# Rebalancing the FFN-phase normalisation and final-norm square sums between the Vector, Scalar and GpSimd engines

A Trainium2 kernel in raw Bass, reviewed for correctness before it was run.

## The reference

~~~python
import jax, jax.numpy as jnp
from jax import lax
import numpy as np
D_MODEL = 1024
BATCH = 1
SEQ = 512
DEPTH = 1
DEC_BATCH = 1
DEC_SEQ = 64
PAST_LEN = 256
CHUNK = 64
Q_BLOCK = 128
N_MEM = 256
FOX_HEADS = 8
FOX_HEAD_DIM = 64
FOX_WIDTH = FOX_HEADS * FOX_HEAD_DIM
MLA_HEADS = 8
MLA_NOPE_DIM = 64
MLA_ROPE_DIM = 32
MLA_V_DIM = 64
MLA_WIDTH = MLA_HEADS * MLA_V_DIM
MLA_Q_RANK = 384
MLA_KV_RANK = 256
MIX_WIDTH = FOX_WIDTH + MLA_WIDTH
MEM_HEADS = 4
MEM_HEAD_DIM = 128
MEM_WIDTH = MEM_HEADS * MEM_HEAD_DIM
D_FF = -(-8 * D_MODEL // (3 * 256)) * 256
ROPE_THETA = 10000.0
RMS_EPS = 1e-6
FORGET_BIAS_INIT = 3.0
FOX_SCALE = FOX_HEAD_DIM ** -0.5
MLA_SCALE = (MLA_NOPE_DIM + MLA_ROPE_DIM) ** -0.5
MEM_SCALE = MEM_HEAD_DIM ** -0.5
IN_SPLITS = (FOX_WIDTH, FOX_WIDTH, FOX_WIDTH, FOX_HEADS, MLA_Q_RANK, MLA_KV_RANK, MLA_ROPE_DIM)
IN_WIDTH = 3 * FOX_WIDTH + FOX_HEADS + MLA_Q_RANK + MLA_KV_RANK + MLA_ROPE_DIM
kernel_name = "hybrid_fox_mla_streaming_step"
def rms_norm(x, g):
    xf = x.astype(jnp.float32)
    y = xf * lax.rsqrt(jnp.mean(xf * xf, axis=-1, keepdims=True) + RMS_EPS)
    return (y * g.astype(jnp.float32)).astype(x.dtype)
def rope_tables(pos):
    half = MLA_ROPE_DIM // 2
    inv = ROPE_THETA ** (-jnp.arange(half, dtype=jnp.float32) / half)
    ang = pos.astype(jnp.float32)[:, None] * inv[None, :]
    return jnp.cos(ang), jnp.sin(ang)
def apply_rope(x, cos, sin):
    xf = x.astype(jnp.float32)
    x1, x2 = jnp.split(xf, 2, axis=-1)
    return jnp.concatenate([x1 * cos - x2 * sin, x2 * cos + x1 * sin], axis=-1).astype(x.dtype)
def attend(q, k, v, q_pos, k_pos, scale, unit, q_bias=None, k_bias=None):
    s = jnp.einsum("bqhd,bkhd->bhqk", q, k).astype(jnp.float32) * scale
    if q_bias is not None:
        s = s + jnp.swapaxes(q_bias, 1, 2)[..., :, None] - jnp.swapaxes(k_bias, 1, 2)[..., None, :]
    visible = (k_pos[None, :] // unit) <= (q_pos[:, None] // unit)
    s = jnp.where(visible, s, -jnp.inf)
    p = jax.nn.softmax(s, axis=-1).astype(v.dtype)
    return jnp.einsum("bhqk,bkhd->bqhd", p, v)
def attend_blocks(q, k, v, q_pos, k_pos, scale, unit, q_bias=None, k_bias=None):
    B, T, H, dk = q.shape
    nb = T // Q_BLOCK
    qb = jnp.swapaxes(q.reshape(B, nb, Q_BLOCK, H, dk), 0, 1)
    pb = q_pos.reshape(nb, Q_BLOCK)
    if q_bias is None:
        out = lax.map(lambda a: attend(a[0], k, v, a[1], k_pos, scale, unit), (qb, pb))
    else:
        bb = jnp.swapaxes(q_bias.reshape(B, nb, Q_BLOCK, H), 0, 1)
        out = lax.map(lambda a: attend(a[0], k, v, a[1], k_pos, scale, unit, a[2], k_bias), (qb, pb, bb))
    return jnp.swapaxes(out, 0, 1).reshape(B, T, H, v.shape[-1])
def project_mixers(h, pos, w_in, b_f, g_cq, w_uq, g_ckv):
    B, T, _ = h.shape
    z = h @ w_in
    offs = np.cumsum(IN_SPLITS)[:-1].tolist()
    q_f, k_f, v_f, f_logit, c_q, c_kv, k_r = jnp.split(z, offs, axis=-1)
    fox_q = q_f.reshape(B, T, FOX_HEADS, FOX_HEAD_DIM)
    fox_k = k_f.reshape(B, T, FOX_HEADS, FOX_HEAD_DIM)
    fox_v = v_f.reshape(B, T, FOX_HEADS, FOX_HEAD_DIM)
    logf = jax.nn.log_sigmoid((f_logit + b_f).astype(jnp.float32))
    cos, sin = rope_tables(pos)
    q_m = (rms_norm(c_q, g_cq) @ w_uq).reshape(B, T, MLA_HEADS, MLA_NOPE_DIM + MLA_ROPE_DIM)
    q_nope, q_rope = jnp.split(q_m, [MLA_NOPE_DIM], axis=-1)
    mla_q = jnp.concatenate([q_nope, apply_rope(q_rope, cos[:, None, :], sin[:, None, :])], axis=-1)
    ckv = rms_norm(c_kv, g_ckv)
    kr = apply_rope(k_r, cos, sin)
    return fox_q, fox_k, fox_v, logf, mla_q, ckv, kr
def mla_keys_values(ckv, kr, w_ukv):
    B, S, _ = ckv.shape
    kv = (ckv @ w_ukv).reshape(B, S, MLA_HEADS, MLA_NOPE_DIM + MLA_V_DIM)
    k_nope, v = jnp.split(kv, [MLA_NOPE_DIM], axis=-1)
    k = jnp.concatenate([k_nope, jnp.broadcast_to(kr[:, :, None, :], (B, S, MLA_HEADS, MLA_ROPE_DIM))], axis=-1)
    return k, v
def memory_kv(mem, g_mem_src, w_mk, w_mv):
    B, M, _ = mem.shape
    m = rms_norm(mem, g_mem_src)
    return ((m @ w_mk).reshape(B, M, MEM_HEADS, MEM_HEAD_DIM),
            (m @ w_mv).reshape(B, M, MEM_HEADS, MEM_HEAD_DIM))
def trunk_layer(x, pos, mem_k, mem_v, past, w):
    (g_mix, w_in, b_f, g_cq, w_uq, g_ckv, w_ukv, g_fox_out, g_mla_out, w_o,
     g_mem, w_mq, w_mo, g_ffn, w_gate, w_up, w_down) = w
    B, T, _ = x.shape
    h = rms_norm(x, g_mix)
    fox_q, fox_k, fox_v, logf, mla_q, ckv, kr = project_mixers(h, pos, w_in, b_f, g_cq, w_uq, g_ckv)
    if past is None:
        cum = jnp.cumsum(logf, axis=1)
        fox_o = attend_blocks(fox_q, fox_k, fox_v, pos, pos, FOX_SCALE, 1, cum, cum)
        mk, mv = mla_keys_values(ckv, kr, w_ukv)
        mla_o = attend_blocks(mla_q, mk, mv, pos, pos, MLA_SCALE, CHUNK)
    else:
        c_fk, c_fv, c_lf, c_ckv, c_kr = past
        P = c_fk.shape[1]
        k_pos = jnp.arange(P + T, dtype=jnp.int32)
        cum = jnp.cumsum(jnp.concatenate([c_lf.astype(jnp.float32), logf], axis=1), axis=1)
        fox_o = attend(fox_q, jnp.concatenate([c_fk, fox_k], axis=1), jnp.concatenate([c_fv, fox_v], axis=1),
                       pos, k_pos, FOX_SCALE, 1, cum[:, P:], cum)
        mk, mv = mla_keys_values(jnp.concatenate([c_ckv, ckv], axis=1), jnp.concatenate([c_kr, kr], axis=1), w_ukv)
        mla_o = attend(mla_q, mk, mv, pos, k_pos, MLA_SCALE, CHUNK)
    mixed = jnp.concatenate([rms_norm(fox_o.reshape(B, T, FOX_WIDTH), g_fox_out),
                             rms_norm(mla_o.reshape(B, T, MLA_WIDTH), g_mla_out)], axis=-1)
    x = x + mixed @ w_o
    q = (rms_norm(x, g_mem) @ w_mq).reshape(B, T, MEM_HEADS, MEM_HEAD_DIM)
    s = jnp.einsum("bqhd,bmhd->bhqm", q, mem_k).astype(jnp.float32) * MEM_SCALE
    p = jax.nn.softmax(s, axis=-1).astype(mem_v.dtype)
    o = jnp.einsum("bhqm,bmhd->bqhd", p, mem_v).reshape(B, T, MEM_WIDTH)
    x = x + o @ w_mo
    hf = rms_norm(x, g_ffn)
    x = x + (jax.nn.silu(hf @ w_gate) * (hf @ w_up)) @ w_down
    return x, (fox_k, fox_v, logf, ckv, kr)
def setup_inputs(seed: int = 0) -> dict:
    key = jax.random.key(seed)
    ks = iter(jax.random.split(key, 40))
    f32 = jnp.float32
    def nrm(shape, scale=1.0):
        return jax.random.normal(next(ks), shape, f32) * scale
    def gain(n):
        return 1.0 + nrm((DEPTH, n), 0.02)
    L = DEPTH
    return {
        "x_prompt": nrm((BATCH, SEQ, D_MODEL)),
        "x_sample": nrm((DEC_BATCH, DEC_SEQ, D_MODEL)),
        "mem_prompt": nrm((BATCH, N_MEM, D_MODEL)),
        "cache_fox_k": nrm((L, DEC_BATCH, PAST_LEN, FOX_HEADS, FOX_HEAD_DIM)),
        "cache_fox_v": nrm((L, DEC_BATCH, PAST_LEN, FOX_HEADS, FOX_HEAD_DIM)),
        "cache_fox_logf": jax.nn.log_sigmoid(FORGET_BIAS_INIT + nrm((L, DEC_BATCH, PAST_LEN, FOX_HEADS))),
        "cache_mla_ckv": nrm((L, DEC_BATCH, PAST_LEN, MLA_KV_RANK)),
        "cache_mla_kr": nrm((L, DEC_BATCH, PAST_LEN, MLA_ROPE_DIM)),
        "cache_mem_k": nrm((L, DEC_BATCH, N_MEM, MEM_HEADS, MEM_HEAD_DIM)),
        "cache_mem_v": nrm((L, DEC_BATCH, N_MEM, MEM_HEADS, MEM_HEAD_DIM)),
        "g_mix": gain(D_MODEL),
        "w_in": nrm((L, D_MODEL, IN_WIDTH), D_MODEL ** -0.5),
        "b_f": FORGET_BIAS_INIT + nrm((L, FOX_HEADS), 0.1),
        "g_cq": gain(MLA_Q_RANK),
        "w_uq": nrm((L, MLA_Q_RANK, MLA_HEADS * (MLA_NOPE_DIM + MLA_ROPE_DIM)), MLA_Q_RANK ** -0.5),
        "g_ckv": gain(MLA_KV_RANK),
        "w_ukv": nrm((L, MLA_KV_RANK, MLA_HEADS * (MLA_NOPE_DIM + MLA_V_DIM)), MLA_KV_RANK ** -0.5),
        "g_fox_out": gain(FOX_WIDTH),
        "g_mla_out": gain(MLA_WIDTH),
        "w_o": nrm((L, MIX_WIDTH, D_MODEL), MIX_WIDTH ** -0.5),
        "g_mem_src": gain(D_MODEL),
        "w_mk": nrm((L, D_MODEL, MEM_WIDTH), D_MODEL ** -0.5),
        "w_mv": nrm((L, D_MODEL, MEM_WIDTH), D_MODEL ** -0.5),
        "g_mem": gain(D_MODEL),
        "w_mq": nrm((L, D_MODEL, MEM_WIDTH), D_MODEL ** -0.5),
        "w_mo": nrm((L, MEM_WIDTH, D_MODEL), MEM_WIDTH ** -0.5),
        "g_ffn": gain(D_MODEL),
        "w_gate": nrm((L, D_MODEL, D_FF), D_MODEL ** -0.5),
        "w_up": nrm((L, D_MODEL, D_FF), D_MODEL ** -0.5),
        "w_down": nrm((L, D_FF, D_MODEL), D_FF ** -0.5),
        "g_final": 1.0 + nrm((D_MODEL,), 0.02),
    }
def reference(x_prompt, x_sample, mem_prompt, cache_fox_k, cache_fox_v, cache_fox_logf,
              cache_mla_ckv, cache_mla_kr, cache_mem_k, cache_mem_v,
              g_mix, w_in, b_f, g_cq, w_uq, g_ckv, w_ukv, g_fox_out, g_mla_out, w_o,
              g_mem_src, w_mk, w_mv, g_mem, w_mq, w_mo, g_ffn, w_gate, w_up, w_down, g_final):
    t_p = x_prompt.shape[1]
    t_s = x_sample.shape[1]
    past_len = cache_fox_k.shape[2]
    pos_p = jnp.arange(t_p, dtype=jnp.int32)
    pos_s = past_len + jnp.arange(t_s, dtype=jnp.int32)
    xp, xs = x_prompt, x_sample
    rows_p, rows_s, mem_p = [], [], []
    for l in range(DEPTH):
        w = (g_mix[l], w_in[l], b_f[l], g_cq[l], w_uq[l], g_ckv[l], w_ukv[l], g_fox_out[l], g_mla_out[l], w_o[l],
             g_mem[l], w_mq[l], w_mo[l], g_ffn[l], w_gate[l], w_up[l], w_down[l])
        mk_p, mv_p = memory_kv(mem_prompt, g_mem_src[l], w_mk[l], w_mv[l])
        xp, rp = trunk_layer(xp, pos_p, mk_p, mv_p, None, w)
        past = (cache_fox_k[l], cache_fox_v[l], cache_fox_logf[l], cache_mla_ckv[l], cache_mla_kr[l])
        xs, rs = trunk_layer(xs, pos_s, cache_mem_k[l], cache_mem_v[l], past, w)
        rows_p.append(rp)
        rows_s.append(rs)
        mem_p.append((mk_p, mv_p))
    y_prompt = rms_norm(xp, g_final)
    y_sample = rms_norm(xs, g_final)
    p_fox_k = jnp.stack([r[0] for r in rows_p])
    p_fox_v = jnp.stack([r[1] for r in rows_p])
    p_fox_logf = jnp.stack([r[2] for r in rows_p])
    p_mla_ckv = jnp.stack([r[3] for r in rows_p])
    p_mla_kr = jnp.stack([r[4] for r in rows_p])
    p_mem_k = jnp.stack([m[0] for m in mem_p])
    p_mem_v = jnp.stack([m[1] for m in mem_p])
    s_fox_k = jnp.stack([r[0] for r in rows_s])
    s_fox_v = jnp.stack([r[1] for r in rows_s])
    s_fox_logf = jnp.stack([r[2] for r in rows_s])
    s_mla_ckv = jnp.stack([r[3] for r in rows_s])
    s_mla_kr = jnp.stack([r[4] for r in rows_s])
    return (y_prompt, y_sample, p_fox_k, p_fox_v, p_fox_logf, p_mla_ckv, p_mla_kr, p_mem_k, p_mem_v,
            s_fox_k, s_fox_v, s_fox_logf, s_mla_ckv, s_mla_kr)
_drawn_inputs = setup_inputs
def setup_inputs(seed=0):
    import zlib
    import numpy as np
    out = dict(_drawn_inputs(seed))
    spreads = {}
    factors = {'g_cq': 5.288,
     'g_ckv': 3.034,
     'g_fox_out': 5.478,
     'g_mla_out': 5.395,
     'g_mem_src': 2.948,
     'g_mem': 8.0,
     'g_ffn': 5.029,
     'g_final': 7.551,
     'cache_mla_ckv': 8.0,
     'cache_mla_kr': 4.365}
    for name, (base, spread) in spreads.items():
        noise = np.random.default_rng([zlib.crc32(name.encode()), seed]).standard_normal(out[name].shape)
        drawn = base * np.exp(spread * noise) if base else spread * noise
        out[name] = __import__('jax').numpy.asarray(drawn.astype(out[name].dtype))
    for name, factor in factors.items():
        out[name] = (out[name] * factor).astype(out[name].dtype)
    return out
~~~

## The kernel before

This version passed the check below.

Parts that the change does not touch are left out, as marked.

~~~python
from contextlib import ExitStack
import numpy as np
import concourse.bass as bass
from concourse import mybir
F32 = mybir.dt.float32
F32R = mybir.dt.float32r
BF16 = mybir.dt.bfloat16
ALU = mybir.AluOpType
ACT = mybir.ActivationFunctionType
AX = mybir.AxisListType.X
D = 1024
TP, TS = 512, 64
T = TP + TS
HT = T // 2
PAST = 256
NK = TP + PAST + TS
HK = NK // 2
H, HD = 8, 64
QR, KVR, RD = 384, 256, 32
NM, MH, MD = 256, 4, 128
FF = 2816
KT = D // 128
FT = FF // 128
TT = 5
WB = 1024
FOX_SCALE = HD ** -0.5
MLA_SCALE = (HD + RD) ** -0.5
MEM_SCALE = MD ** -0.5
EPS = 1e-6
BIG = 3.0e38
MASKED = -1.0e30
B_G, B_CQ2, B_CKV, B_V, B_QK = 0, 4, 5, 7, 11
B_UQ = (19, 21, 22, 24)
B_KV = (20, 23)
B_WOF, B_MK, B_WOM, B_MV, B_MQ = (25, 26, 28, 30), (27, 29, 31, 33), (32, 34, 36, 38), (35, 37, 39, 41), (40, 42, 43, 44)
B_MO = 45
B_FRONT = 49
BLOCK_COLS = [768 if b < 4 or b in B_UQ else 1024 for b in range(B_FRONT)]
BLOCK_AT = [sum(BLOCK_COLS[:b]) for b in range(B_FRONT + 1)]
DOWN_K = (8, 8, 6)
TICKS = 80
LAST = 96
QK_AT = (1, 3, 5, 7, 10, 12, 15, 17, 20, 22)
UQ_AT = (25, 34, 38, 48, 50, 56, 64, 70)
KP_AT = (30, 40, 54, 60)
V_AT = ((27, 32, 33, 42, 43, 44, 45), (52, 53, 58, 62, 63, 66, 67))
RB_AT = (23, 28, 36, 46, 68, 74, 80, 86)
FC_AT = 59
FR_AT = 72
WO_AT = (76, 78, 82, 84, 88, 90, 92, 94)
CHUNKS = sorted([t + k for t in UQ_AT + KP_AT + RB_AT + WO_AT + (FR_AT,) for k in (0, 1)]
# ... lines 52 to 55 left out
FILLER_END = {14: QK_AT[1], 15: QK_AT[3], 16: QK_AT[5], 17: QK_AT[7], 18: QK_AT[9], 19: UQ_AT[1] + 1, 20: V_AT[0][6], 21: UQ_AT[3] + 1, 22: UQ_AT[5] + 1, 23: V_AT[1][6],
              24: UQ_AT[7] + 1, 25: WO_AT[1] + 1, 26: WO_AT[3] + 1, 28: WO_AT[5] + 1, 30: WO_AT[7] + 1}
G_MIX, G_CQ, G_CKV, G_OUT, G_MEM, G_FFN, G_FIN, G_SRC, G_BF = 0, 8, 11, 13, 21, 29, 37, 45, 53
C_GAIN, C_ID, C_TABQ, C_TABK, C_MASK = 0, 64, 192, 192 + T, 192 + 2 * T
C_END = C_MASK + 256
S_EPS, S_RCM, S_RC2, S_T10, S_F10, S_NMAX, S_SUM, S_RI, S_COL, S_RCC, S_MCOL, S_MRC = (
    0, 1, 6, 11, 21, 31, 36, (56, 80), 66, 71, 76, 78)
S_LSD, S_LRC = S_SUM, S_SUM + 10
def tok(tt):
    return 128 if tt < 4 else TS
def build(nc, i_, o_, cum_dram):
# ... lines 67 to 187 left out
    with ExitStack() as ctx:
        ps = ctx.enter_context(nc.psum_tensor("ps", [128, 8, 512], F32))
        flat = ps[:, :, :].rearrange("p a b -> p (a b)")
        def sem(name):
            return ctx.enter_context(nc.semaphore(name))
# ... lines 193 to 265 left out
        PAIR_QK = (3, 0, 1, 2, 3, 0, 1, 2)
        PAIR_WOM = (3, 0, 1, 3, 0, 1, 3, 0)
        PAIR_MQ = (3, 0, 2, 2)
        PAIR_MO = (2, 1, 0, 3, 2, 1, 0, 3)
        P_AT = (0, 128, 384, 768, 1280)
# ... lines 271 to 283 left out
        T_OF = {0: 2, 1: 3, 2: 1, 3: 4}
        t_hi = [th[0][:, :, :], th[1][:, :, :], th[2][:, :, :], hhi[:, 0:4, x_high]]
        t_lo = [tl[0][:, :, :], tl[1][:, :, :], tl[2][:, :, :], hlo[:, 0:4, x_high]]
        W_X = [(t[:, 0:4, x_low], l[:, 0:4, x_low]) for t, l in ((hhi, hlo),)] + [(hhi[:, 4:8, x_low], hlo[:, 4:8, x_low])] \
            + [(t_hi[n], t_lo[n]) for n in range(4)] + [(hhi[:, 4:8, x_high], hlo[:, 4:8, x_high])]
        W_T = {2: 17, 3: 18, 4: 19, 5: 20}
        NW = FT - 2
        DOWN = [(m, c) for c in range(3) for m in range(2)] + [(m, c) for m in range(2, KT) for c in range(3)]
        DOWN_W = [128 * DOWN_K[c] for m, c in DOWN]
        V_S, V_G1, V_U2, V_U3, V_L2, V_L3, V_UH, V_U4, V_L4, V_U1, V_G2, V_GR, V_L6, V_HID = 1, 5, 6, 7, 8, 9, 10, 11, 12, 13, 14, 15, 16, 17
        V_OVER = {V_G1: 1, V_U2: 2, V_U3: 3, V_UH: 4, V_U4: 5, V_U1: 6, V_G2: 7, V_GR: 8, V_HID: 9}
        V_0, V_N = 8, 17
        V_LAST = V_0 + V_N * (NW - 1)
        W_FREE = {1: V_G2, 2: V_U2, 3: V_U3, 4: V_U4, 5: V_U1}
        W_SUM = {2: 1, 3: 3, 4: 0, 6: 2}
        W_LOW = {2: V_L2, 3: V_L3, 4: V_L4, 6: V_L6}
        W_POOL = {0: 1, 1: 2, 5: 3}
        W_BANK = (0, 1, 2, 3, 4, 5, 1)
# ... lines 302 to 362 left out
        def _(pe):
# ... lines 364 to 752 left out
            def memout(m, k0=0, k1=4):
                b, pair = B_MO + m // 2, PAIR_MO[m]
                if k0 == 0:
# ... lines 756 to 763 left out
                    elif m > 3:
                        pe.wait_ge(r_x, 8 + m - 3)
                for k in range(k0, k1):
                    if m < 2:
# ... lines 768 to 774 left out
            QUERY_AT = {0: (2, 0, 1), 1: (2, 1, 2), 2: (2, 2, 3), 3: (2, 3, 4), 4: (2, 4, 5), 5: (2, 5, 6), 6: (2, 6, 8),
# ... lines 776 to 798 left out
            for c in range(4):
                pe.wait_ge(g_lo, c + 1)
                pe.wait_ge(r_x, 8 + (7, 6, 5, 8)[c])
                if c == 2:
                    pe.wait_ge(n_rs, 5)
                for k in range(KT):
                    if c == 0:
                        pe.wait_ge(r_lo, 8 + k + 1)
                    if c == 1 and k == 4:
                        pe.wait_ge(n_rc, 5)
                        for tt in range(TT):
                            bank, at = (4 + tt, HT) if tt < 4 else (7, HT + 128)
                            mm = spread(ps[:, bank, at:512], small[:, S_RCC:S_RCC + 5], range(tt, tt + 1))
                        mm.then_inc(n_row, 1)
                    for half in range(2):
                        cc = slice(half * HT, half * HT + HT)
# ... lines 815 to 817 left out
                if c == 0:
                    pe.wait_ge(r_acc, 7 + 7)
                    pe.wait_ge(r_x, 8 + 8)
                    columns(7, sqacc, at=HT + 192).then_inc(n_col, 1)
            def seven(p):
                for j in range(7):
# ... lines 824 to 854 left out
                        pe.wait_ge(s_hidlo, t + 1)
                    for half in range(2):
                        cc = slice(half * HT, half * HT + HT)
                        mm = product(ps[:, 4 * (m % 2) + 2 + half, 0:HT], [ffw(n, lo, DOWN_K[c], 128)[:, k, :] for lo in (0, 1)],
                                     [h_tile(t)[:, cc], hidlo[:, t, cc]], t == 0, t == FT - 1)
                if k1 == DOWN_K[c]:
                    mm.then_inc(g_used, 1)
            pe.wait_ge(w_vec, V_LAST + V_OVER[V_U3])
            for c in range(2):
                for k in range(0, DOWN_K[c], 2):
                    down_part(2 * c, k, k + 2)
                    down_part(2 * c + 1, k, k + 2)
            for n in range(4, 3 * KT - 3):
                m, c = DOWN[n]
                if m >= 2 and c == 0:
                    pe.wait_ge(r_x, 16 + m - 1)
                down_part(n, 0, DOWN_K[c])
            def last_columns(half):
                pe.wait_ge(r_acc, 14 + 8 + half)
                for n in range(3):
                    at = half * HT + 96 * n
                    mm = nc.tensor.matmul(ps[0:96, 4 + half, n:n + 1], sqacc[:, at:at + 96], ones[:, 0:1], start=True, stop=True)
                mm.then_inc(n_col, 1)
            def last_rows(half):
                pe.wait_ge(n_rc, 6 + half)
                for n in range(3):
                    at = S_LRC + 3 * half + n
                    mm = nc.tensor.transpose(ps[:, half, 96 * n:96 * n + 96], small[0:96, at:at + 1].to_broadcast([96, 128]),
                                             ident[0:96, 0:96])
                mm.then_inc(n_row, 1)
            pe.wait_ge(r_x, 16 + KT - 2)
            for half in range(2):
                cc = slice(half * HT, half * HT + HT)
                for c in range(3):
                    n, kn = 3 * (KT - 1) + c, DOWN_K[c]
                    if half == 0:
                        pe.wait_ge(g_lo, 4 + 3 * NW + n + 1)
# ... lines 892 to 906 left out
        def _(act):
# ... lines 908 to 922 left out
            for j in range(KT):
                act.wait_ge(s_x[j], 16)
                activation(hhi[:, j, :], xs[:, j, :], scale=gains[:, G_MIX + j:G_MIX + j + 1]).then_inc(s_hhi, 1)
                if j == 0:
                    act.wait_ge(f_load[0], 16)
# ... lines 928 to 930 left out
                if j == 1:
                    activation(sqacc[:, 0:T], xs[:, 0, :], ACT.Square).then_inc(s_sq, 1)
                elif j > 1:
                    need(act, s_acc, j - 3)
                    activation(tmp2[:, (j - 1) % 2, :], xs[:, j - 1, :], ACT.Square).then_inc(s_sq, 1)
            act.wait_ge(s_acc, 5)
            activation(tmp2[:, 1, :], xs[:, 7, :], ACT.Square).then_inc(s_sq, 1)
            split(3)
            split(4)
            act.wait_ge(s_gdone, 2)
            activation(halves(cqhi[:, 0, :]), two(0), scale=gains[:, G_CQ:G_CQ + 1]).then_inc(s_cqhi, 1)
            activation(halves(sq2[:, 0:T]), two(0), ACT.Square).then_inc(s_cqsq, 1)
            used(act, 3)
            activation(halves(cqhi[:, 1, :]), two(1), scale=gains[:, G_CQ + 1:G_CQ + 2]).then_inc(s_cqhi, 1)
            act.wait_ge(s_acc, 7)
            activation(halves(tmp2[:, 0, :]), two(1), ACT.Square).then_inc(s_cqsq, 1)
            split(5)
            act.wait_ge(n_col, 1)
            deviation(small[:, S_RCM:S_RCM + 5], ps[:, 0, 0:5], D).then_inc(n_sd, 1)
            used(act, B_CQ2)
            activation(halves(cqhi[:, 2, :]), two(3), scale=gains[:, G_CQ + 2:G_CQ + 3]).then_inc(s_cqhi, 1)
            activation(halves(tmp2[:, 1, :]), two(3), ACT.Square).then_inc(s_cqsq, 1)
            split(6)
            for j in range(2):
                used(act, B_CKV + j)
                activation(halves(ckvf[:, j, 0:T]), two((1, 3)[j])).then_inc(s_kvev, 1)
                if j == 0:
                    activation(halves(sqacc[:, 0:T]), two(1), ACT.Square).then_inc(s_kvsq, 1)
                    split(7)
                else:
                    act.wait_ge(s_cqacc, 1)
                    activation(halves(tmp2[:, 0, :]), two(3), ACT.Square).then_inc(s_kvsq, 1)
            split(8)
            split(9)
# ... lines 965 to 967 left out
            act.wait_ge(s_cv, 48)
            act.wait_ge(s_init, 2)
            for t in (5, 6):
                activation(va[:, :, t, :, :], vst[:, t, :].rearrange("p (g h e) -> p g h e", g=2, h=4)).then_inc(s_vhi, 1)
# ... lines 972 to 1027 left out
            def high(j):
                act.wait_ge(s_fev, nth(RB_AT[j] + 1) + 1)
                activation(hhi[:, j, :], out_of(j), scale=gains[:, G_OUT + j:G_OUT + j + 1]).then_inc(s_ohi, 1)
                if j == 0:
                    act.wait_ge(x_qlo, H)
                    act.wait_ge(x_qdup, H)
                    activation(sqacc[:, 0:T], out_of(j), ACT.Square).then_inc(s_osq, 1)
                elif j == 4:
                    act.wait_ge(s_fdone, nth(FC_AT) + 1)
                    activation(sqacc[:, 0:T], out_of(j), ACT.Square).then_inc(s_osq, 1)
                else:
                    if j == 1:
# ... lines 1040 to 1042 left out
                    need(act, s_oacc, j - 2 if j < 4 else j - 3)
                    activation(tmp2[:, j % 2, :], out_of(j), ACT.Square).then_inc(s_osq, 1)
            HIGH_AT = (26, 31, 41, 51, 71, 77, 83, 89)
            QUERY_HI_AT = {1: 2, 2: 3, 9: 4, 10: 5, 19: 6, 20: 7}
            KEY_HI_AT = {5: 2, 6: 3, 14: 4, 15: 5, 23: 6, 28: 7}
            SPLIT_AT = {2: 16, 4: 17, 8: 18, 13: 19, 18: 20, 23: 21, 36: 22, 46: 23, 52: 24, 59: 25, 68: 26, 73: 27, 82: 28, 86: 29,
                        87: 30, 92: 31, 93: 32}
            for s in range(LAST + 1):
# ... lines 1051 to 1090 left out
                if s in (70, 71):
                    k = 4 * (s - 70)
                    act.wait_ge(s_qk, 70)
                    activation(msq[:, k:k + 4, :].rearrange("p a b -> p (a b)"), memf[:, k:k + 4, :].rearrange("p a b -> p (a b)"),
                               ACT.Square).then_inc(s_mmact, 1)
                if 74 <= s < 82:
                    k = s - 74
                    activation(memh[:, k, :], memf[:, k, :], scale=gains[:, G_SRC + k:G_SRC + k + 1]).then_inc(s_mmact, 1)
            def memory_key_hi(m):
                act.wait_ge(s_mkev, m + 1)
# ... lines 1101 to 1106 left out
            for m in range(8):
                act.wait_ge(r_x, m + 1)
                if m == 0:
                    activation(sqacc[:, 0:T], xa[:, 0, :], ACT.Square).then_inc(r_sq, 1)
                else:
                    need(act, r_acc, m - 2)
                    activation(two(PAIR_WOM[m]), halves(xa[:, m, :]), ACT.Square).then_inc(r_sq, 1)
                if m < 4:
                    activation(hhi[:, m, :], xa[:, m, :], scale=gains[:, G_MEM + m:G_MEM + m + 1]).then_inc(r_hi, 1)
                if m == 1:
                    split(35)
# ... lines 1118 to 1127 left out
            for m in range(4, 8):
                activation(hhi[:, m, :], xa[:, m, :], scale=gains[:, G_MEM + m:G_MEM + m + 1]).then_inc(r_hi, 1)
            split(41)
            split(42)
# ... lines 1132 to 1137 left out
            for t in range(2):
                activation(vmf[:, t, :], ps[:, 4 + t, :], scale=small[:, S_MRC + t:S_MRC + t + 1]).then_inc(s_mvev, 1)
            split(44)
            act.wait_ge(s_mqev, 2)
# ... lines 1142 to 1170 left out
            for m in range(8):
                act.wait_ge(r_x, 8 + m + 1)
                if m == 0:
                    activation(sqacc[:, 0:T], xb[:, 0, :], ACT.Square).then_inc(r_sq, 1)
                else:
                    need(act, r_acc, 7 + m - 2)
                    activation(tmp2[:, m % 2, :], xb[:, m, :], ACT.Square).then_inc(r_sq, 1)
                activation(hhi[:, m, :], xb[:, m, :], scale=gains[:, G_FFN + m:G_FFN + m + 1]).then_inc(r_hi, 1)
                if m == 1:
                    split(48)
                elif m == 2:
                    act.wait_ge(s_out, 32)
                    part(0)
                elif m == 4:
                    used(act, 46)
                    part(1)
                elif m == 6:
                    used(act, 47)
                    part(2)
            used(act, 48)
            part(3)
            act.wait_ge(n_col, 5)
            deviation(small[:, S_COL:S_COL + 5], ps[:, 7, HT + 192:HT + 197], D).then_inc(n_sd, 1)
            def t_high(n):
                act.wait_ge(t_f, T_OF[n])
                activation(t_hi[n], tf[:, T_OF[n] - 1, :, :]).then_inc(r_hi, 1)
            def op_high(j, p):
                raw = w_raw(p)
                if p == (0, None):
                    act.wait_ge(g_used, (1, 1, 2, 2, 3, 3, 4)[j])
                else:
                    reach(act, g_used, 4 + j + 1, 7, back(p))
                if j in (0, 1, 5):
                    act.wait_ge(w_load[p[0] % 2], 32 * (p[0] // 2 + 1)) if p[1] is None else \
                        act.wait_ge(w_load[p[0] % 2], p[1] * 32 + 32 * (p[0] // 2 + 1))
                    src = raw[:, 1, 512:1024] if j == 5 else raw[:, 0, 512 * j:512 * j + 512]
                else:
                    n = W_SUM[j]
                    sums_done(act, n, p)
                    src = ss[:, n, :]
                    if j == 4:
                        src = first_sum(p)
# ... lines 1213 to 1226 left out
            def gate_silu(q):
                if q == (NW - 1, None):
                    act.wait_ge(w_vec, V_LAST + 8)
                else:
                    reach(act, w_vec, V_0 + V_GR, V_N, q)
                activation(tmp2[:, 0, :], tmp2[:, 0, :], ACT.Silu).then_inc(w_copy, 2 if q[1] is None else 1)
            def early_silu(t):
                act.wait_ge(s_gr, t + 1)
                activation(tmp2[:, 0, :], tmp2[:, 0, :], ACT.Silu).then_inc(s_silu, 1)
            first = (0, None)
            early_silu(0)
# ... lines 1238 to 1263 left out
            G_END = 4 + 7 * NW
# ... lines 1265 to 1284 left out
            down_part(2)
            gate_silu(last)
            for t in range(8, 12):
                hid_high(t)
            down_part(3)
            for t in range(12, 21):
                hid_high(t)
            act.wait_ge(w_vec, V_LAST + 9)
            hid_high(21)
            for m in range(KT):
                for c in range(3):
                    n = 3 * m + c + 4
                    if n < KT * len(DOWN_K):
                        down_part(n)
                if m == KT - 2:
                    activation(small[0:96, S_LSD:S_LSD + 1], small[0:96, S_EPS:S_EPS + 1], ACT.Sqrt)
                if m < KT - 1:
                    act.wait_ge(r_x, 16 + m + 1)
                    need(act, r_acc, 14 + m)
                    activation(tmp2[:, 0, :], xb[:, m, :], ACT.Square).then_inc(r_sq, 1)
            for half in range(2):
                cc = slice(half * HT, half * HT + HT)
                act.wait_ge(r_x, 16 + KT + half)
                act.wait_ge(r_acc, 14 + KT - 1)
                activation(tmp2[:, 0, cc], xb[:, KT - 1, cc], ACT.Square).then_inc(r_sq, 1)
                act.wait_ge(n_col, 6 + half)
                activation(small[0:96, S_LSD + 3 * half:S_LSD + 3 * half + 3], ps[0:96, 4 + half, 0:3], ACT.Sqrt,
                           bias=small[0:96, S_EPS:S_EPS + 1], scale=1.0 / D).then_inc(n_sd, 1)
        @block.vector
        def _(dve):
            v = nc.vector
            def gain(g, j):
                return gains[:, g + j:g + j + 1]
            v.memset(ones[:, :], 1.0)
            v.memset(small[:, 1:96], 1.0)
            v.memset(sqacc[:, T:TT * 128], 1.0)
            v.memset(sq2[:, T:TT * 128], 1.0)
            v.memset(probs[0:TS, P_AT[4] + 320:P_AT[4] + 384], 0.0)
            v.memset(small[:, S_EPS:S_EPS + 1], EPS).then_inc(s_init, 1)
            def add_square(j):
                dve.wait_ge(s_sq, j + 1)
                need(dve, s_acc, j - 1)
                v.tensor_tensor(sqacc[:, 0:T], sqacc[:, 0:T], tmp2[:, j % 2, :], ALU.add).then_inc(s_acc, 1)
            dve.wait_ge(z_hi, 1)
            v.tensor_tensor(wlo[:, 0, 0:384], wraw[:, 0, 0:384], f(whi[:, 0, 0:384]), ALU.subtract).then_inc(z_lo, 1)
# ... lines 1330 to 1338 left out
            dve.wait_ge(s_hlo, KT)
            v.memset(vst[64:128, 6, :], 0.0).then_inc(s_init, 1)
            def cq_low(j, pair):
                dve.wait_ge(s_cqhi, j + 1)
# ... lines 1343 to 1345 left out
            def cq_add(j):
                dve.wait_ge(s_cqsq, j + 1)
                need(dve, s_cqacc, j - 1)
                v.tensor_tensor(sq2[:, 0:T], sq2[:, 0:T], tmp2[:, j - 1, :], ALU.add).then_inc(s_cqacc, 1)
            cq_low(0, 0)
            cq_low(1, 1)
# ... lines 1352 to 1361 left out
            cq_add(2)
            dve.wait_ge(n_row, 1)
            v.tensor_copy(rstd[:, :], rows2(0)).then_inc(n_rs, 1)
            dve.wait_ge(n_rs, 1)
            ta, tb = vst[64:96, 0:2, 0:HT], vst[64:96, 2:4, 0:HT]
            za, zb = tabk[0:8, :], ncum[:, 0:T]
            v.tensor_tensor(halves(za), two(2)[0:8], halves(rstd[0:8, :]), ALU.mult).then_inc(s_f, 1)
            v.tensor_tensor(tabk[64:128, :], tabk[64:128, :], rstd[64:128, :], ALU.mult).then_inc(s_kr, 1)
            dve.wait_ge(s_f, 1)
            v.tensor_scalar(za, za, gains[0:8, G_BF:G_BF + 1], None, ALU.add).then_inc(s_kr, 1)
            dve.wait_ge(s_kr, 1)
            v.tensor_tensor(ta, two(2)[64:96], halves(tabk[64:96, :]), ALU.mult).then_inc(s_krt, 1)
# ... lines 1374 to 1381 left out
            dve.wait_ge(s_kvsq, 2)
            v.tensor_tensor(sqacc[:, 0:T], sqacc[:, 0:T], tmp2[:, 0, :], ALU.add).then_inc(s_kvacc, 1)
            dve.wait_ge(s_ccol, 1)
            dve.wait_ge(s_rc2, 1)
# ... lines 1386 to 1445 left out
            for i in range(3):
# ... lines 1447 to 1457 left out
                else:
                    v.tensor_tensor(halves(kt[:, 0:T]), two(pair), halves(rstd[:, :]), ALU.mult).then_inc(s_qkev, 1)
                    key_dup(0)
                    key_dup(1)
# ... lines 1462 to 1550 left out
            REST_AT = {5: 17, 9: 18, 14: 19, 19: 20, 24: 21, 37: 22, 47: 23, 53: 24, 60: 25, 69: 26, 75: 27, 83: 28, 87: 29, 88: 30, 93: 31, 94: 32}
            LOW_AT = (27, 32, 42, 52, 72, 78, 84, 90)
            QUERY_DUP_AT = {1: 2, 2: 3, 9: 4, 10: 5, 19: 6, 20: 7}
            MEMORY_LO_AT = (75, 76, 77, 80, 81, 82, 83, 84)
            KEY_DUP_AT = {5: 2, 6: 3, 14: 4, 15: 5, 23: 6, 26: 7}
            for s in range(LAST + 1):
# ... lines 1557 to 1591 left out
                if s in (92, 93):
                    dve.wait_ge(n_rs, 2)
                    memory_key(s - 92)
                if s == 95:
# ... lines 1596 to 1603 left out
                if s in MEMORY_LO_AT:
                    k = MEMORY_LO_AT.index(s)
                    dve.wait_ge(s_mmact, 2 + k + 1)
                    v.scalar_tensor_tensor(meml[:, k, :], memf[:, k, :], gain(G_SRC, k), f(memh[:, k, :]),
                                           ALU.mult, ALU.subtract).then_inc(s_mmlo, 1)
            dve.wait_ge(n_row, 3)
            dve.wait_ge(s_xa1, 16)
            v.tensor_copy(rstd[:, :], rows2(4)).then_inc(n_rs, 1)
            memory_key(2)
            dve.wait_ge(n_rs, 3)
            def low2(m):
                dve.wait_ge(r_hi, m + 1)
                v.scalar_tensor_tensor(hlo[:, m, :], xa[:, m, :], gain(G_MEM, m), f(hhi[:, m, :]),
                                       ALU.mult, ALU.subtract).then_inc(r_lo, 1)
            def square_sum(m, at, count, source=None):
                dve.wait_ge(r_sq, at + m + 1)
                need(dve, r_acc, count + m - 1)
                v.tensor_tensor(halves(sqacc[:, 0:T]), halves(sqacc[:, 0:T]), source or halves(tmp2[:, m % 2, :]), ALU.add)\
                    .then_inc(r_acc, 1)
            for m in range(8):
                if m % 2:
# ... lines 1625 to 1627 left out
                if m > 0:
                    dve.wait_ge(r_x, m)
                v.tensor_tensor(two(PAIR_WOM[m]), two(PAIR_WOM[m]), halves(rstd[:, :]), ALU.mult).then_inc(s_wmt, 1)
                dve.wait_ge(s_wmt, m + 1)
                v.tensor_tensor(halves(xa[:, m, :]), halves(xa[:, m, :]), two(PAIR_WOM[m]), ALU.add).then_inc(r_x, 1)
                if m == 1:
                    memory_key(3)
# ... lines 1635 to 1641 left out
            def norm_rows(nth_, bank):
                dve.wait_ge(n_sd, nth_)
                v.reciprocal(small[:, S_RCC:S_RCC + 5], small[:, S_COL:S_COL + 5]).then_inc(n_rc, 1)
                dve.wait_ge(n_row, nth_)
                v.tensor_copy(rstd[:, :], rows2(bank)).then_inc(n_rs, 1)
                dve.wait_ge(n_rs, nth_)
            norm_rows(4, 2)
            def query(h):
# ... lines 1650 to 1693 left out
            for m in range(8):
                if m % 2:
                    used(dve, B_MO + m // 2)
                else:
                    dve.wait_ge(s_gdone, 7 + m // 2)
                v.tensor_tensor(halves(xb[:, m, :]), two(PAIR_MO[m]), halves(xa[:, m, :]), ALU.add).then_inc(r_x, 1)
                if m >= 1:
                    low3(m - 1)
# ... lines 1702 to 1705 left out
            def t_sum(n, a, b):
                dve.wait_ge(x_hf, KT)
                if n in (2, 4):
                    dve.wait_ge(t_f, n - 1 if n == 2 else 2)
# ... lines 1710 to 1714 left out
            def early_gate(t):
                dve.wait_ge(g_used, 2 * t + 1)
                v.tensor_tensor(halves(gt), two(2 * t), halves(rstd[:, :]), ALU.mult).then_inc(s_gr, 1)
            def early_hidden(t):
                dve.wait_ge(g_used, 2 * t + 2)
# ... lines 1720 to 1729 left out
                if p != (0, None):
                    reach(dve, w_vec, V_0 - V_N, V_N, p)
                    reach(dve, w_copy, -2, 3, p)
                    a21 = p_a21
                v.tensor_tensor(first_sum(p), a21, a22, ALU.add).then_inc(w_vec, 1)
                sums_done(dve, 0, p)
                v.tensor_tensor(ss[:, 1, :], first_sum(p), a11, ALU.subtract).then_inc(w_vec, 1)
                sums_done(dve, 1, p)
                v.tensor_tensor(ss[:, 2, :], a12, ss[:, 1, :], ALU.subtract).then_inc(w_vec, 1)
                v.tensor_tensor(ss[:, 3, :], a11, a21, ALU.subtract).then_inc(w_vec, 1)
            def op_rest(j, p):
                reach(dve, g_hi, 4 + j + 1, 7, p)
                src = first_sum(p) if j == 4 else ss[:, W_SUM[j], :]
                v.tensor_tensor(w_operand(1, j), src, f(w_operand(0, j)), ALU.subtract).then_inc(w_vec, 1)
            first = (0, None)
            dve.wait_ge(n_sd, 5)
            v.reciprocal(small[:, S_RCC:S_RCC + 5], small[:, S_COL:S_COL + 5]).then_inc(n_rc, 1)
            weight_sums(first)
            dve.wait_ge(n_row, 5)
            v.tensor_copy(rstd[:, 0:TP].rearrange("p (a b) -> p a b", a=4), ps[:, 4:8, HT:HT + 128])
            v.tensor_copy(rstd[:, TP:T], ps[:, 7, HT + 128:HT + 192]).then_inc(n_rs, 1)
            dve.wait_ge(n_rs, 5)
            early_gate(0)
            early_hidden(0)
            t_sum(1, hf[:, 0:4, x_high], hf[:, 0:4, x_low])
            t_sum(2, hf[:, 4:8, x_high], tf[:, 0, :, :])
            t_sum(3, hf[:, 4:8, x_high], hf[:, 0:4, x_high])
            t_sum(4, hf[:, 4:8, x_low], tf[:, 1, :, :])
            op_rest(2, first)
            t_rest(0)
            op_rest(3, first)
            t_rest(1)
            early_gate(1)
            t_rest(2)
            op_rest(4, first)
            early_hidden(1)
            t_rest(3)
            op_rest(6, first)
            v.memset(sqacc[:, 0:T], 0.0).then_inc(s_init, 1)
            def own(p, step):
                if p == (NW, None):
                    dve.wait_ge(w_vec, V_LAST + V_OVER[step])
                else:
                    reach(dve, w_vec, V_0 - V_N + step, V_N, p)
            def gate_low(p, q):
                reach(dve, w_copy, 2, 3, q)
                reach(dve, g_used, 4 + 2, 7, q)
                reach(dve, w_vec, V_0 - V_N, V_N, p)
                v.tensor_tensor(gt[:, x_low], ps[:, 1, 0:HT], pp[:, 0, :], ALU.add).then_inc(w_vec, 1)
            def second(p, q):
                reach(dve, g_used, 4 + 3, 7, q)
                v.tensor_tensor(pp[:, 1, :], ps[:, 2, 0:HT], pp[:, 0, :], ALU.add).then_inc(w_vec, 1)
            def third(p, q):
                reach(dve, g_used, 4 + 4, 7, q)
                own(p, V_U2)
                v.tensor_tensor(pp[:, 2, :], ps[:, 3, 0:HT], pp[:, 1, :], ALU.add).then_inc(w_vec, 1)
            def up_high(p, q):
# ... lines 1787 to 1796 left out
            def hidden(p, q):
# ... lines 1798 to 1800 left out
                own(p, V_G2)
                v.tensor_tensor(gt, gt, rstd[:, :], ALU.mult).then_inc(w_vec, 1)
                if p != (NW, None):
                    op_rest(6, p)
# ... lines 1805 to 1828 left out
            second(over, last)
            hid_rest(0)
            hid_rest(1)
            third(over, last)
            hid_rest(2)
            up_high(over, last)
            hid_rest(3)
            up_low(over, last)
            hidden(over, last)
            for t in range(5, FT):
                hid_rest(t)
            def residual(m, count, cols, src, scale):
                v.tensor_tensor(scale(ut[:, cols]), src, scale(rstd[:, cols]), ALU.mult).then_inc(s_dsc, 1)
                dve.wait_ge(s_dsc, count + 1)
                v.tensor_tensor(xb[:, m, cols], xb[:, m, cols], ut[:, cols], ALU.add).then_inc(r_x, 1)
            def squares(count, cols):
                dve.wait_ge(r_x, 16 + count + 1)
                dve.wait_ge(r_sq, 16 + count + 1)
                dve.wait_ge(s_init, 3)
                need(dve, r_acc, 14 + count)
                v.tensor_tensor(sqacc[:, cols], sqacc[:, cols], tmp2[:, 0, cols], ALU.add).then_inc(r_acc, 1)
            for m in range(KT - 1):
                dve.wait_ge(g_used, 4 + 7 * NW + (5 + m if m < 2 else 3 * m + 3))
                residual(m, m, slice(0, T), two(2 * (m % 2) + 1), halves)
                squares(m, slice(0, T))
            def reciprocals(half):
                dve.wait_ge(n_sd, 6 + half)
                v.reciprocal(small[0:96, S_LRC + 3 * half:S_LRC + 3 * half + 3], small[0:96, S_LSD + 3 * half:S_LSD + 3 * half + 3])\
                    .then_inc(n_rc, 1)
            def outputs(half, tiles):
                cc = slice(half * HT, half * HT + HT)
                dve.wait_ge(n_row, 6 + half)
                for j in tiles:
                    v.scalar_tensor_tensor(xb[:, j, cc], xb[:, j, cc], gain(G_FIN, j), ps[:, half, 0:HT], ALU.mult, ALU.mult)\
                        .then_inc(s_y, 1)
            dve.wait_ge(d_half, 1)
            residual(KT - 1, KT - 1, x_low, ps[:, 6, 0:HT], lambda a: a)
            squares(KT - 1, x_low)
            reciprocals(0)
            outputs(0, range(4))
            dve.wait_ge(g_used, 4 + 7 * NW + 3 * KT)
            residual(KT - 1, KT, x_high, ps[:, 7, 0:HT], lambda a: a)
            outputs(0, range(4, 6))
# ... lines 1872 to 1876 left out
        def _(pool):
# ... lines 1878 to 1927 left out
            REST_AT = {2: 16}
            HIGH_AT = (26, 31, 41, 51, 71, 77, 83, 89)
            QUERY_LO_AT = {1: 2, 2: 3, 9: 4, 10: 5, 19: 6, 20: 7}
            KEY_LO_AT = {5: 2, 6: 3, 14: 4, 15: 5, 23: 6, 28: 7}
            RB_BUILD = (12, 26, 31, 41, 51, 70, 76, 82)
            KR_AT = (30, 32, 37, 42)
            for s in range(LAST + 1):
# ... lines 1935 to 1964 left out
                if s - 1 in HIGH_AT and s not in (HIGH_AT[0] + 1, HIGH_AT[4] + 1):
                    j = HIGH_AT.index(s - 1)
                    pool.wait_ge(s_osq, j + 1)
                    need(pool, s_oacc, j - 1 if j < 4 else j - 2)
                    g.tensor_tensor(sqacc[:, 0:T], sqacc[:, 0:T], tmp2[:, j % 2, :], ALU.add).then_inc(s_oacc, 1)
            def memory_key_lo(m):
                pool.wait_ge(s_mkhi, m + 1)
# ... lines 1972 to 1981 left out
            memory_key_lo(3)
            rest(41)
            rest(42)
            for b in range(43, 49):
                rest(b)
            def remainder(c):
                pool.wait_ge(g_hi, c + 1)
                g.tensor_tensor(ffw(c, 1, 1, WB)[:, 0, :], wraw[:, c % 2, :], f(ffw(c, 0, 1, WB)[:, 0, :]), ALU.subtract)\
                    .then_inc(g_lo, 1)
            def gained(m):
                pool.wait_ge(r_x, 8 + m + 1)
                g.tensor_scalar(hf[:, m, :], xb[:, m, :], gains[:, G_FFN + m:G_FFN + m + 1], None, ALU.mult).then_inc(x_hf, 1)
            for m in range(3):
                gained(m)
            remainder(0)
            gained(3)
            gained(4)
            remainder(1)
            gained(5)
            gained(6)
            remainder(2)
            gained(7)
            remainder(3)
            def op_low(j, p):
                raw = w_raw(p)
                reach(pool, g_hi, 4 + j + 1, 7, p)
                src = raw[:, 1, 512:1024] if j == 5 else raw[:, 0, 512 * j:512 * j + 512]
                g.tensor_tensor(w_operand(1, j), src, f(w_operand(0, j)), ALU.subtract).then_inc(g_lo, 1)
            def step(p):
                for j in W_POOL:
                    op_low(j, p)
            step((0, None))
            with pool.Fori(0, NW // 2 - 1) as i:
                for e in range(2):
                    step((1 + e, i))
            step((NW - 1, None))
            for n in range(KT * len(DOWN_K)):
                w = DOWN_W[n]
                pool.wait_ge(g_hi, 4 + 7 * NW + n + 1)
                g.tensor_tensor(ffw(n, 1, 1, w)[:, 0, :], (wraw2, wraw)[n % 4 // 2][:, n % 2, 0:w], f(ffw(n, 0, 1, w)[:, 0, :]),
                                ALU.subtract).then_inc(g_lo, 1)
        @block.sync
        def _(sp):
# ... lines 2025 to 2030 left out
            def packed(name, k):
                return i_[name].rearrange("p (k n) -> p k n", k=k)
            sp.dma_start(gains[:, :], i_["consts"][:, C_GAIN:C_GAIN + 64]).then_inc(s_gain, 16)
            sp.dma_start(wraw[:, 0, 0:384], i_["w_front"][:, 0:384]).then_inc(z_load, 16)
            x_tile(0, xs)
# ... lines 2036 to 2047 left out
            for b in range(4, 8):
                load(b)
            sp.wait_ge(s_init, 2)
            sp.wait_ge(s_sq, KT)
            cv = packed("fox_v", 3)
# ... lines 2053 to 2081 left out
            for c in range(4):
                gate_sums(c)
            def new_keys(p, ready, count):
                sp.wait_ge(ready, count)
                sp.dma_start(o_["fox_k"][:, T * p:T * p + T], kt[:, 0:T]).then_inc(s_kst[p], 16)
            def past_keys(p):
# ... lines 2088 to 2150 left out
            def pair_load(p):
                raw = w_raw(p)
                for c in range(2):
# ... lines 2154 to 2157 left out
                    sp.dma_start(raw[:, c, :], src).then_inc(w_load[p[0] % 2], 16)
            sp.wait_ge(r_x, 8 + 8)
            pair_load((0, None))
            sp.wait_ge(g_lo, 4)
# ... lines 2162 to 2286 left out
OUTS = dict(y=(128, KT * T), fox_k=(128, 4 * T), fox_v=(128, TT * 512), logf=(H, T), ckv=(128, 2 * T), kr=(RD, T),
            mem_k=(128, MH * NM), mem_v=(128, 2 * 512))
def kernel(x_prompt, x_sample, mem_prompt, cache_fox_k, cache_fox_v, cache_fox_logf, cache_mla_ckv, cache_mla_kr,
# ... lines 2290 to 2297 left out
    i_ = {k: nc.dram_tensor(k, a.shape, F32, kind="ExternalInput").ap() for k, a in ins.items()}
    o_ = {k: nc.dram_tensor("out_" + k, shape, F32, kind="ExternalOutput").ap() for k, shape in OUTS.items()}
    cum = nc.dram_tensor("gate_sums", (H, 3, NK), F32, kind="Internal").ap()
# ... lines 2301 to 2304 left out
~~~

## The change

The change takes work off the busy Vector and GpSimd queues around the feed-forward block. ScalarE now produces the last three gained tiles `hf[:, 5:8]` and copies the broadcast reciprocal deviation from PSUM into `rstd`. The final square accumulator is no longer cleared to zero. The square of tile 0 is written straight into `sqacc`, DVE adds only tiles 1 to 7, and the `r_acc` thresholds that the final sum keeps move down by one.

~~~diff
--- before.py
+++ after.py
@@ -869,9 +869,9 @@
                 if m >= 2 and c == 0:
                     pe.wait_ge(r_x, 16 + m - 1)
                 down_part(n, 0, DOWN_K[c])
             def last_columns(half):
-                pe.wait_ge(r_acc, 14 + 8 + half)
+                pe.wait_ge(r_acc, 13 + 8 + half)
                 for n in range(3):
                     at = half * HT + 96 * n
                     mm = nc.tensor.matmul(ps[0:96, 4 + half, n:n + 1], sqacc[:, at:at + 96], ones[:, 0:1], start=True, stop=True)
                 mm.then_inc(n_col, 1)
@@ -1186,12 +1186,17 @@
                     part(1)
                 elif m == 6:
                     used(act, 47)
                     part(2)
+            for m in range(5, 8):
+                activation(hf[:, m, :], xb[:, m, :], scale=gains[:, G_FFN + m:G_FFN + m + 1]).then_inc(x_hf, 1)
             used(act, 48)
             part(3)
             act.wait_ge(n_col, 5)
             deviation(small[:, S_COL:S_COL + 5], ps[:, 7, HT + 192:HT + 197], D).then_inc(n_sd, 1)
+            act.wait_ge(n_row, 5)
+            activation(rstd[:, 0:TP].rearrange("p (a b) -> p a b", a=4), ps[:, 4:8, HT:HT + 128])
+            activation(rstd[:, TP:T], ps[:, 7, HT + 128:HT + 192]).then_inc(n_rs, 1)
             def t_high(n):
                 act.wait_ge(t_f, T_OF[n])
                 activation(t_hi[n], tf[:, T_OF[n] - 1, :, :]).then_inc(r_hi, 1)
             def op_high(j, p):
@@ -1299,14 +1304,15 @@
                 if m == KT - 2:
                     activation(small[0:96, S_LSD:S_LSD + 1], small[0:96, S_EPS:S_EPS + 1], ACT.Sqrt)
                 if m < KT - 1:
                     act.wait_ge(r_x, 16 + m + 1)
-                    need(act, r_acc, 14 + m)
-                    activation(tmp2[:, 0, :], xb[:, m, :], ACT.Square).then_inc(r_sq, 1)
+                    if m > 1:
+                        act.wait_ge(r_acc, 13 + m)
+                    activation(tmp2[:, 0, :] if m else sqacc[:, 0:T], xb[:, m, :], ACT.Square).then_inc(r_sq, 1)
             for half in range(2):
                 cc = slice(half * HT, half * HT + HT)
                 act.wait_ge(r_x, 16 + KT + half)
-                act.wait_ge(r_acc, 14 + KT - 1)
+                act.wait_ge(r_acc, 13 + KT - 1)
                 activation(tmp2[:, 0, cc], xb[:, KT - 1, cc], ACT.Square).then_inc(r_sq, 1)
                 act.wait_ge(n_col, 6 + half)
                 activation(small[0:96, S_LSD + 3 * half:S_LSD + 3 * half + 3], ps[0:96, 4 + half, 0:3], ACT.Sqrt,
                            bias=small[0:96, S_EPS:S_EPS + 1], scale=1.0 / D).then_inc(n_sd, 1)
@@ -1744,11 +1750,8 @@
             first = (0, None)
             dve.wait_ge(n_sd, 5)
             v.reciprocal(small[:, S_RCC:S_RCC + 5], small[:, S_COL:S_COL + 5]).then_inc(n_rc, 1)
             weight_sums(first)
-            dve.wait_ge(n_row, 5)
-            v.tensor_copy(rstd[:, 0:TP].rearrange("p (a b) -> p a b", a=4), ps[:, 4:8, HT:HT + 128])
-            v.tensor_copy(rstd[:, TP:T], ps[:, 7, HT + 128:HT + 192]).then_inc(n_rs, 1)
             dve.wait_ge(n_rs, 5)
             early_gate(0)
             early_hidden(0)
             t_sum(1, hf[:, 0:4, x_high], hf[:, 0:4, x_low])
@@ -1764,9 +1767,8 @@
             op_rest(4, first)
             early_hidden(1)
             t_rest(3)
             op_rest(6, first)
-            v.memset(sqacc[:, 0:T], 0.0).then_inc(s_init, 1)
             def own(p, step):
                 if p == (NW, None):
                     dve.wait_ge(w_vec, V_LAST + V_OVER[step])
                 else:
@@ -1843,15 +1845,17 @@
                 v.tensor_tensor(xb[:, m, cols], xb[:, m, cols], ut[:, cols], ALU.add).then_inc(r_x, 1)
             def squares(count, cols):
                 dve.wait_ge(r_x, 16 + count + 1)
                 dve.wait_ge(r_sq, 16 + count + 1)
-                dve.wait_ge(s_init, 3)
-                need(dve, r_acc, 14 + count)
+                dve.wait_ge(r_acc, 13 + count)
                 v.tensor_tensor(sqacc[:, cols], sqacc[:, cols], tmp2[:, 0, cols], ALU.add).then_inc(r_acc, 1)
             for m in range(KT - 1):
                 dve.wait_ge(g_used, 4 + 7 * NW + (5 + m if m < 2 else 3 * m + 3))
                 residual(m, m, slice(0, T), two(2 * (m % 2) + 1), halves)
-                squares(m, slice(0, T))
+                if m:
+                    squares(m, slice(0, T))
+                else:
+                    dve.wait_ge(r_x, 16 + 1)
             def reciprocals(half):
                 dve.wait_ge(n_sd, 6 + half)
                 v.reciprocal(small[0:96, S_LRC + 3 * half:S_LRC + 3 * half + 3], small[0:96, S_LSD + 3 * half:S_LSD + 3 * half + 3])\
                     .then_inc(n_rc, 1)
@@ -1996,12 +2000,9 @@
             remainder(0)
             gained(3)
             gained(4)
             remainder(1)
-            gained(5)
-            gained(6)
             remainder(2)
-            gained(7)
             remainder(3)
             def op_low(j, p):
                 raw = w_raw(p)
                 reach(pool, g_hi, 4 + j + 1, 7, p)
~~~

## The check

The check is the build for the chip, then a run in the instruction-level simulator with its race detector on. The run must end, and the outputs must be finite and agree with the reference within bounds. The ways it can end:

A. it passes
B. a data race: two accesses to the same memory (SBUF, PSUM or DRAM) that nothing orders, a PSUM bank conflict among them
C. a semaphore race: a wait that different increments can meet, or an increment or clear that is not ordered with a wait and can change what the wait sees
D. deadlock or hang: instructions wait on each other for ever, whether the build finds the cycle, the simulator stops, or the run times out
E. NaN or inf turns up in an output or on the way
F. wrong values: finite, but they differ from the reference by more than the check allows
G. a read of memory that was never written or still holds another tile's data, or an access out of bounds
H. the build refuses the kernel: no space, an operand or instruction that the hardware rules do not allow, or a check of the builder such as low-precision accumulation
I. the chip stops the program with an error

## The review, before the run

**Final square sum, counts.** `r_acc` stands at 14 after the two earlier norms.
- DVE now calls `squares` for m = 1..6, which gives 15..20. The two halves of tile 7 give 21 and 22. The high-half call itself is not shown.
- `last_columns` waits `13 + 8 + half`, which is 21 and 22. This matches.
- ACT before writing `tmp2[:, 0, :]` at m = 2..6 waits `13 + m`, which is 15..19. Each value is the count after `squares(m - 1)`, the previous reader of that buffer.
- For tile 7, ACT waits `13 + KT - 1` = 20, the count after `squares(6)`.
- Inside `squares`, `13 + count` gives 14 for count 1 (already true), 15 for count 2, 20 for the low half and 21 for the high half. All are reachable and each orders the add after the previous one.

**`r_sq` and `r_x`.** ACT still increments `r_sq` for m = 0, so tile m is done at 17 + m. `squares(1)` waits for 18, which covers both the direct write to `sqacc` (17) and tile 1's square. The `r_x` increments are untouched.

**First write to `sqacc`.**
- Its last reader was PE's `columns(7, sqacc, at=HT + 192)`. ACT has passed `act.wait_ge(n_col, 5)`, and PE had waited `r_acc` 14, so the earlier DVE adds are ordered too.
- The old zero from the early memset had to survive until the end, so nothing else writes this range in between.
- Removing the memset leaves `s_init` at 2. The wait for 3 is removed with it, and the visible remaining waits ask for 2.

**`tmp2[:, 0, :]` at m = 1 has no `r_acc` wait.** Tile 0 no longer uses the buffer. The earlier hidden-product reader is covered by `act.wait_ge(w_vec, V_LAST + 9)` and then `r_x` 18.

**`ut` reuse on DVE.** With `squares(0)` skipped, `dve.wait_ge(r_x, 16 + 1)` still holds back the overwrite of `ut` by `residual(1)`.

**`rstd` and banks 4–7.**
- PE writes the rows at c = 1, k = 4 after `n_rc` 5 and signals `n_row` 5. ACT waits for that.
- PE's next use of banks 4 and 5 is at c = 2, behind `pe.wait_ge(n_rs, 5)`. c = 1 appears to run in banks 2 and 3.
- Only the second copy increments `n_rs`, as in the DVE pair it replaces. In-order completion on one engine covers the first.
- The fifth `n_rs` increment now comes from ACT. It follows `n_rc` 5, which DVE issues after its own wait for `n_rs` 4, so no earlier wait can be met by it.
- Earlier DVE reads of `rstd` in the query phase feed PE and the residual before `n_row` 5.

**Deadlock.** ACT's new wait on `n_row` 5 needs PE through c = 0 and half of c = 1, `g_lo` 2, and DVE's reciprocal. ACT has issued `part(3)` and `n_sd` 5 by then. DVE issues the reciprocal before `weight_sums`. The next ACT step, `early_silu(0)`, already depended on `n_rs` 5 through `early_gate(0)`. No cycle appears.

**`x_hf`.** Five GpSimd and three ACT increments make 8. The visible consumer waits `KT` = 8, so all must arrive and their order does not matter. ACT writes the tiles after `r_x` 16, so every `xb` tile is final.

**Orderings GpSimd lost with `gained(5..7)`.** `remainder(2)` and `remainder(3)` still wait on `g_hi` 3 and 4. ACT signals these after `r_x` 15 and 16, so the same ordering arrives transitively.

**Operands and numerics.** Plain and per-partition-scaled ACT copies, multi-bank PSUM reads and a Square into `sqacc` all have precedents here. The sum loses only an addition to zero.

**Least trusted place.** The storage of `hf[:, 5:8]` is not shown. If it overlays an older buffer, ACT must be ordered after that buffer's last use. ACT holds `r_x` 16, `s_out` 32 and `used(act, 47)`, which covers what the visible GpSimd path had waited on.

A 87%, B 5%, C 3%, D 2%, E 0.5%, F 1%, G 0.5%, H 0.5%, I 0.5%

Forecast: A.

## The result

The version passed the check. It also gave the right result on a Trainium2 chip.

## An earlier try

An earlier version of this change failed with a data race:

~~~text
RaceCondition: Single-core race (core 0)
WRITE(tmp2_60) without proper synchronization with prior op READ(tmp2_60) which is DVE instruction #884, but this WRITE is only synchronized with DVE instructions through #883.
Prior Instruction I-8399 : DVE TensorTensor wait:S[s_dsc]>=1 out=[dt.float32@xb_77_set:[[4608, 128], [1, 576]]] in=[dt.float32@xb_77_set:[[4608, 128], [1, 576]], dt.float32@tmp2_60_set+576:[[1152, 128], [1, 576]]] op=AluOpType.add  update:S[r_x]++1
Current Instruction I-8401 : DVE TensorTensor wait:S[g_used]>=150 out=[dt.float32@tmp2_60_set+576:[[1152, 128], [1, 576]]] in=[dt.float32@ps_set+3072:[[4096, 128], [512, 2], [1, 288]], dt.float32@rstd_58_set:[[576, 128], [1, 576]]] op=AluOpType.mult  update:S[s_dsc]++1
~~~

From that version to this one:

~~~diff
--- before.py
+++ after.py
@@ -1847,18 +1847,20 @@
                 dve.wait_ge(r_x, 16 + count + 1)
                 dve.wait_ge(r_sq, 16 + count + 1)
                 dve.wait_ge(r_acc, 13 + count)
                 v.tensor_tensor(sqacc[:, cols], sqacc[:, cols], tmp2[:, 0, cols], ALU.add).then_inc(r_acc, 1)
             for m in range(KT - 1):
                 dve.wait_ge(g_used, 4 + 7 * NW + (5 + m if m < 2 else 3 * m + 3))
                 residual(m, m, slice(0, T), two(2 * (m % 2) + 1), halves)
                 if m:
                     squares(m, slice(0, T))
+                else:
+                    dve.wait_ge(r_x, 16 + 1)
             def reciprocals(half):
                 dve.wait_ge(n_sd, 6 + half)
                 v.reciprocal(small[0:96, S_LRC + 3 * half:S_LRC + 3 * half + 3], small[0:96, S_LSD + 3 * half:S_LSD + 3 * half + 3])\
                     .then_inc(n_rc, 1)
             def outputs(half, tiles):
                 cc = slice(half * HT, half * HT + HT)
                 dve.wait_ge(n_row, 6 + half)
                 for j in tiles:
                     v.scalar_tensor_tensor(xb[:, j, cc], xb[:, j, cc], gain(G_FIN, j), ps[:, half, 0:HT], ALU.mult, ALU.mult)\
~~~

## Which parts matter

Each of these was run through the same check:

- the change without its part at lines 1190 to 1194 (from `used(act, 48)`) of the kernel before: deadlocked ("DeadlockException: Deadlock detected! / simulate(): machine quiescent with 44 timeline(s) still parked — deadlock: /   core 0 I-3798: parked on DeviceAcquire { device: Engine { engine: PE, component: WAIT_STAGE }, role: OTHER, parts: DeviceParts { mask: 65535, mode: 0 } }")
- the change without its part at lines 1303 to 1308 (from `need(act, r_acc, 14 + m)`) of the kernel before: deadlocked ("DeadlockException: Deadlock detected! / simulate(): machine quiescent with 53 timeline(s) still parked — deadlock: /   core 0 I-4836: parked on DeviceAcquire { device: Engine { engine: PE, component: WAIT_STAGE }, role: OTHER, parts: DeviceParts { mask: 65535, mode: 0 } }")
- the change without its part at lines 1768 to 1848 (from `v.memset(sqacc[:, 0:T], 0.0).then_inc(s_init, 1)`) of the kernel before: deadlocked ("DeadlockException: Deadlock detected! / simulate(): machine quiescent with 19 timeline(s) still parked — deadlock: /   core 0 I-4922: parked on SemWait { wait: SyncWait { sync_type: semaphore, id: 145, ant_name: Some("r_x"), wait_mode: sem_ge_imm, wait_value: Some(19), wait_reg: None }, receive_overhead_ns: 12 }")

## Why

**`ut` after the skipped `squares(0)`.** This is the one place where an earlier try failed.
- `residual(0)` multiplies into `ut`, waits for `s_dsc`, then adds `ut` into `xb` and raises `r_x` to 17. `residual(1)` multiplies into `ut` again.
- In the kernel before, `dve.wait_ge(r_x, 16 + count + 1)` in `squares(0)` stood between the two. Skipping the call removed that wait along with the add.
- The earlier try raced there. The prior op waits `S[s_dsc]>=1`, which is `count + 1` at count 0. The current op waits `S[g_used]>=150`, and with `NW` = 20, 4 + 140 + 5 + 1 = 150 is m = 1. Both are on DVE, so queue order was not accepted as an ordering.
- `dve.wait_ge(r_x, 16 + 1)` in the `else` restores it. The diff from that try holds only this repair.

**The shifted `r_acc` counts.** The count starts at 14, and `squares(m)` now brings it to 14 + m for m = 1 to 6.
- ACT waits `13 + m`, the count after `squares(m - 1)`, the last reader of `tmp2[:, 0, :]`.
- With ACT's old part kept, `need(act, r_acc, 14 + m)` stands before ACT's square of tile 1 and asks for 15. The holder of 15 is the add in `squares(1)`, which stands after DVE's wait for `r_sq` 18. ACT's tile 1 square gives 18, so each waits for the other. That run deadlocked.
- With the old `need(dve, r_acc, 14 + count)` kept, `squares(1)` waits for 15, which only its own later add can give. That run deadlocked too. The printed waiter wants `r_x` 19, which `residual(2)` gives, later in DVE's order. The line does not name the engine.
- Both readings take `need` as a plain wait for positive counts; its definition is left out.
- `last_columns` now waits for 21 and 22. At the old 22 and 23, 23 would never come (not run).

**The first write to `sqacc`.** PE's column sum waits for `r_acc` 14 and signals `n_col` 5. ACT passes `act.wait_ge(n_col, 5)` long before its tile 0 square overwrites the buffer. `squares(1)` waits for `r_sq` 18, which covers that write (17) and tile 1's square. With the memset gone and the counts consistent, leaving tile 0 in `tmp2` would have made the adds accumulate onto the previous norm's sum (not run to a result; the run that kept ACT's old part deadlocked first).

**`rstd` on ACT.** The fifth `n_rs` increment now exists only in ACT's added lines.
- Without that part, PE's wait before c = 2 and DVE's wait after `weight_sums(first)` can never be met. That run deadlocked. The same part carries the three `hf` tiles, so the run does not test them separately.
- Placement matters. The copies wait for `n_row` 5, which PE gives after `n_rc` 5, which DVE gives after `n_sd` 5. ACT gives `n_sd` 5 in `deviation`, ahead of the copies. Copies placed before `deviation` would close a cycle (not run).
- PE enters c = 2 only behind `pe.wait_ge(n_rs, 5)`, which keeps its later writes off banks being copied.

**`hf` and `x_hf`.** Five GpSimd tiles and three ACT tiles make 8, and `t_sum` waits for `KT`. Keeping GpSimd's three as well would write those tiles twice and let the count pass 8 with a tile missing (not run).

**Not settled.** No run isolates GpSimd's removed lines, the memset's removal alone, or the new `last_columns` values. What lies under `hf[:, 5:8]` is in left-out lines; only the whole pass speaks for it.

## On a chip

The version also gave the right result on a Trainium2 chip, so the main question a simulator pass leaves open is answered for that run, as the result states. One right result does not prove every ordering; for those the race detector's pass and the waits in the code are the evidence.

## The review in hindsight

The forecast was right. The deciding step was counting every `r_acc` and `r_sq` value with the first call to `squares` gone, then asking what else that call had been ordering. The line "`dve.wait_ge(r_x, 16 + 1)` still holds back the overwrite of `ut` by `residual(1)`" names exactly the access pair on which the earlier try raced.

The deadlock paragraph also followed the right chain, from ACT's `n_row` 5 back to `n_sd` 5 already issued.

One step was thin. "Earlier DVE reads of `rstd` in the query phase feed PE and the residual before `n_row` 5" quotes no wait, though the writer of `rstd` had just moved from DVE to ACT, which makes this a cross-engine overwrite. The pass bears the claim out. Part of that phase is in left-out lines, but the visible chain from `n_rc` 5 through PE to `n_row` 5 could have been named there.

The place given least trust, the storage of `hf[:, 5:8]`, proved sound.

## What to carry to other kernels

When a call is dropped from a loop for its first trip, list every wait inside it and ask which later access each was ordering; the work may be unneeded while the wait is not. Queue order on one Vector queue did not satisfy the race detector when a second instruction overwrote what the first reads, so check for a wait between two such instructions: the race above was of that kind. When one increment disappears, recount every threshold on that semaphore in every engine; two of the part-left-out runs deadlocked on a threshold that kept its old value.
